# A change to a kernel

A Trainium2 kernel in raw Bass. Each change is traced through the code before it is run; then its result is given, and at the end why.

## The inputs

From the reference program:

~~~python
D_MODEL = 1024
BATCH = 1
SEQ = 512
DEPTH = 1
CHUNK = 64
D_MIX = D_MODEL
D_SSM = D_MIX // 2
D_ATT = D_MIX - D_SSM
SSM_GROUP = 16
N_SSM_GROUPS = D_SSM // SSM_GROUP
SSM_STATE = 64
HEAD_DIM = 64
N_HEADS = D_ATT // HEAD_DIM
LEFT_CHUNKS = 8
BAND = (LEFT_CHUNKS + 1) * CHUNK
MAX_REL = 128
D_FF = -(-8 * D_MODEL // (3 * 256)) * 256
D_IN = D_SSM + 3 * D_ATT
EPS = 1e-6
DT_MIN = 1e-3
DT_MAX = 1e-1
DEPTH_2 = 4
N_MIXERS = 3
SB_HEAD_DIM = 128
SB_HEADS = D_MODEL // SB_HEAD_DIM
DIFF_HALF_DIM = 128
DIFF_HEADS = D_MODEL // (2 * DIFF_HALF_DIM)
MEM_HEAD_DIM = 64
MEM_HEADS = 4
MEM_LEN = 256
MEM_WIDTH = MEM_HEADS * MEM_HEAD_DIM
MIX_WIDTH = D_MODEL
IN_WIDTH = 3 * MIX_WIDTH + MEM_WIDTH
OUT_IN_WIDTH = MIX_WIDTH + MEM_WIDTH
CONV_WIDTH = 3
D_FF_2 = -(-8 * D_MODEL // (3 * 256)) * 256
BLOCK_Q = 128
N_DIFF = (DEPTH_2 + 1) // 3
N_CONV = DEPTH_2 // 3
NORM_EPS = 1e-6
HEAD_NORM_EPS = 1e-5
LAMBDA_STD = 0.1
_drawn_inputs = setup_inputs
def setup_inputs(seed=0):
    out = dict(first_inputs(seed))
    for name, value in second_inputs(seed + 1).items():
        if name != "x":
            out[name + "_2"] = value
    return out
def setup_inputs(seed=0):
    import zlib
    import numpy as np
    out = dict(_drawn_inputs(seed))
    spreads = {}
    factors = {'ssm_lam_re': 8.0,
     'ssm_b_glu': 6.737,
     'lam_k1_2': 8.0,
     'g_diff_head_2': 4.678,
     'g_mem_2': 8.0,
     'g_final_2': 2.741}
    for name, (base, spread) in spreads.items():
        noise = np.random.default_rng([zlib.crc32(name.encode()), seed]).standard_normal(out[name].shape)
        drawn = base * np.exp(spread * noise) if base else spread * noise
        out[name] = __import__('jax').numpy.asarray(drawn.astype(out[name].dtype))
    for name, factor in factors.items():
        out[name] = (out[name] * factor).astype(out[name].dtype)
    return out
~~~

## The kernel

This version passes the check below. Parts that the changes do not touch are left out, as marked.

~~~python
import math
from contextlib import ExitStack
import concourse.bass as bass
from concourse import mybir
F32 = mybir.dt.float32
F32R = mybir.dt.float32r
ALU = mybir.AluOpType
ACT = mybir.ActivationFunctionType
AX = mybir.AxisListType
P = 128
T = 512
TT = T // P
# ... lines 13 to 15 left out
KF = FF // P
DS = 512
GRP, HG, NS = 32, 16, 64
# ... lines 19 to 22 left out
NH2, DH2 = 8, 128
MEM, MH, MD = 256, 4, 64
WIN2 = 3 * D + MH * MD
KO = (D + MH * MD) // P
BANK = 512
UNIT = 2048
# ... lines 29 to 38 left out
ZK = {0: 0, 1: 512, 3: 896, 2: 1024}
ZQ = {0: 0, 2: 128, 3: 512, 1: 1024}
ZW = 1280
def wk(j):
    return T - P * j
def wq(i):
    return P * (i + 1)
# ... lines 46 to 64 left out
DZ = [20, 28, 36, 48]
def at_slot(table, s, after=0):
    return [h for h, n in enumerate(table) if n is not None and n + after == s]
# ... lines 68 to 85 left out
def build(nc, A, out, ext_dram):
    with ExitStack() as ctx:
        sems = {}
        def S(name):
            if name not in sems:
                sems[name] = ctx.enter_context(nc.semaphore(name))
            return sems[name]
        top = [1152]
        def at(name, offset, shape, dt=F32):
            return nc.alloc_sbuf_tensor_at(name, shape, dt, offset=offset)
# ... lines 96 to 103 left out
        A0 = place(KF * 2 * T * 4)
# ... lines 105 to 206 left out
        ps = ctx.enter_context(nc.psum_tensor("ps", [P, 8 * BANK], F32))
        def bank(b, w=BANK, off=0):
            return ps[:, b * BANK + off:b * BANK + off + w]
# ... lines 210 to 248 left out
        acc_free = S("acc_free")
# ... lines 250 to 265 left out
        def g_in(l):
            return G_L0 + sum(evictions(m) + 22 for m in range(l))
        def g_gu(l):
            return g_in(l) + evictions(l)
        def evicted(n, half):
            return n + 1 if n < 2 else 2 + 2 * (n - 2) + half + 1
# ... lines 272 to 290 left out
        pw_re = at("pw_re", A0 + 61440, [P, ST, 5])
        pw_neg = at("pw_neg", A0 + 61760, [P, ST, 5])
        pc_re = at("pc_re", A0 + 62080, [P, ST, 4])
        pc_im = at("pc_im", A0 + 62336, [P, ST, 4])
# ... lines 295 to 298 left out
        pbuf = [at(f"pbuf{i}", H0 + 5120 * i, [P, ZW]) for i in range(2)]
        ptb = [at(f"ptb{i}", H0 + 10240 + 6144 * i, [P, ZW]) for i in range(2)]
# ... lines 301 to 303 left out
        yg = at("yg", H0 + 24576, [P, 4, T])
        gh = at("gh", A0, [P, 4, T], F32R)
        gl = at("gl", A0 + 8192, [P, 4, T], F32R)
        sig = at("sig", H0 + 16384, [P, 4, T])
        qp = [at(f"qp{i}", QKV2 + 12288 * i, [P, 2, T]) for i in range(2)]
        kp = [at(f"kp{i}", QKV2 + 12288 * i + 4096, [P, 2, T]) for i in range(2)]
        vp = [at(f"vp{i}", QKV2 + 12288 * i + 8192, [P, TT, 256]) for i in range(2)]
        TMP = QKV2 + 24576
        rest = at("rest", TMP, [P, ZW + 8])
        stick = at("stick", TMP + 5152, [P, ZW])
# ... lines 314 to 320 stand in the diff
        dneg = at("dneg", SQB0, [P, T])
        dist = at("dist", SQB0 + 2048, [P, T])
        mp = [at(f"mp{i}", A0 + (4 + 2 * i) * 2 * T * 4, [P, 4, MEM]) for i in range(2)]
        mt = at("mt", A0 + 5 * 2 * T * 4, [P, 2, T])
        cv = at("cv", SQB0, [P, T + 2])
        cy = [at(f"cy{i}", US0 + 2048 * i, [P, T]) for i in range(2)]
        def bc(ap2, n):
            m = ap2.shape[1]
            return ap2.rearrange("p (a m) -> p a m", a=1).broadcast_to([P, n, m])
        def bcl(ap2, n):
# ... lines 331 to 336 left out
        def _(sp):
# ... lines 338 to 344 left out
            def load(slot, kn, cn, src, need):
                dst = raw[:, slot, 0:kn * cn].rearrange("p (k n) -> p k n", n=cn)
                if need is not None:
                    sp.wait_ge(lo_made, need)
                sp.dma_start(dst, src).then_inc(loaded[slot], 16)
# ... lines 350 to 370 left out
            for half in range(2):
                dst = raw[:, 0, UNIT // 2 * half:UNIT // 2 * half + UNIT // 2].rearrange("p (k n) -> p k n", n=256)
                sp.dma_start(dst, w_in1[:, 4 * half:4 * half + 4, 0:256]).then_inc(loaded[0] if half else S("half_loaded"), 16)
            sp.dma_start(xtok[:, :, 512:1024], x_rows[:, :, 512:1024]).then_inc(S("x_part2"), 16)
            load(1, KD, 256, w_in1[:, :, 256:512], None)
            def small(dst, src):
                n_small[0] += 1
                sp.dma_start(dst, src).then_inc(S("small_loaded"), 16)
# ... lines 379 to 409 left out
            rows = bass.AP(tensor=ext_dram.tensor, offset=0, ap=[[640, NH1], [0, P], [1, 639]])
            sp.dma_start(skew[:, :, 0:639], rows).then_inc(S("skewed"), 16)
# ... lines 412 to 414 left out
            def bias(h):
                if h >= 2:
                    sp.wait_ge(S("a1_s"), 4 * (h - 1))
                else:
                    sp.wait_ge(acc_free, 6)
# ... lines 420 to 463 left out
        def _(pool):
# ... lines 465 to 473 left out
            g.affine_select(out=ident[:, :], in_=ident[:, :], compare_op=ALU.not_equal, fill=1.0,
                            base=0, pattern=[[-1, P]], channel_multiplier=1).then_inc(const_ready, 1)
            g.affine_select(out=mask[:, :], in_=mask[:, :], compare_op=ALU.is_gt, fill=0.0,
                            base=0, pattern=[[-1, P]], channel_multiplier=1).then_inc(const_ready, 1)
            g.affine_select(out=upper[:, :], in_=upper[:, :], compare_op=ALU.is_gt, fill=1.0,
                            base=0, pattern=[[-1, P]], channel_multiplier=1).then_inc(const_ready, 1)
# ... lines 480 to 559 left out
            for r, o in ((0, pc_re), (1, pc_im)):
                link(g.tensor_tensor(t1, pw_re[:, :, 0:4], bcl(pr(12 + r), 4), ALU.mult))
                link(g.tensor_tensor(t2, pw_neg[:, :, 0:4], bcl(pr(13 - r), 4), ALU.mult))
                g.tensor_tensor(o[:, :, :], t1, t2, ALU.subtract if r else ALU.add).then_inc(S("pc_ready"), 1)
# ... lines 564 to 571 left out
            for n in range(4):
# ... lines 573 to 577 left out
                if n == 1:
# ... lines 579 to 581 left out
                    pool.wait_ge(acc_free, 6)
# ... lines 583 to 591 left out
        def _(act):
# ... lines 593 to 779 left out
            def small_vectors():
# ... lines 781 to 785 left out
                for r in range(2):
                    src = bank(5 + r).rearrange("p (i g h) -> p i g h", i=ST, g=2)
                    for gi in range(2):
                        rows = slice(NS * gi, NS * gi + NS)
                        a.activation(cc[rows, r, :, :], src[rows, :, gi, :], ACT.Copy).then_inc(S("cols_ready"), 1)
# ... lines 791 to 827 left out
            def tap_rows(half):
                act.wait_ge(S("k_added"), half + 1)
                taps = bank(4, 2 * BANK).rearrange("p (i n) -> p i n", i=8)
                for q in range(4):
                    rows = slice(32 * (3 - q), 32 * (3 - q) + 32)
                    a.activation(tm[rows, 8 * half:8 * half + 8, 32 * q:P], taps[rows, :, 0:P - 32 * q], ACT.Copy).then_inc(S("t_rows"), 1)
            def probs_out(h):
# ... lines 835 to 837 left out
                a.activation(ptb[h % 2][:, :], bank(3, ZW), ACT.Copy).then_inc(S("a1_pt"), 1)
# ... lines 839 to 950 left out
            def memory_exp(l, h, src):
                m = MH * l + h
                act.wait_ge(S("m_ngm"), m + 1)
                if m >= 2:
                    act.wait_ge(S("m_tr"), m - 1)
# ... lines 956 to 958 left out
            def memory_turned(l, h, b):
                m = MH * l + h
                act.wait_ge(S("m_tr"), m + 1)
                if m:
                    act.wait_ge(S("m_pv"), m)
                a.activation(mt[:, :, :], ps[:, b * BANK:(b + 2) * BANK].rearrange("p (a n) -> p a n", a=2),
                             ACT.Copy).then_inc(S("m_pt"), 1)
            def memory_high(l, f):
                act.wait_ge(S("m_pv"), MH * l + 2 * f + 2)
# ... lines 968 to 975 left out
            def memory_slot(l, s):
                for h in at_slot(MZ, s):
                    memory_exp(l, h, bank(6, 2 * BANK))
                for h in at_slot(MTR, s):
                    memory_turned(l, h, 0)
                for h in at_slot(MPV, s, 1):
                    if h % 2:
                        memory_high(l, h // 2)
            def stick_slot(idx, s):
                for h in at_slot(KQK, s):
                    n, l = NH2 * idx + h, 3 * idx
                    act.wait_ge(acc_free, g_in(l) + evicted(2 + 3 * (h // 2), h % 2))
                    if n:
                        act.wait_ge(S("k_z"), n)
                    for m, b in enumerate((qp, kp)):
                        a.activation(qk_hi[:, m, :], b[h // 2 % 2][:, h % 2, :], ACT.Copy).then_inc(S("qk_hi"), 1)
                for h in at_slot(KZ, s):
                    act.wait_ge(S("k_z"), NH2 * idx + h + 1)
                    a.activation(rest[:, 0:ZW], ps[:, 0:ZW], ACT.Sigmoid, scale=-1.0).then_inc(S("k_sigmoid"), 1)
                    a.activation(stick[:, :], ps[:, 0:ZW], ACT.Sigmoid).then_inc(S("k_sigmoid"), 1)
                for h in at_slot(KPV, s, 1):
                    act.wait_ge(S("k_o"), NH2 * idx + h + 1)
                    a.activation(act2[:, h, 0, :], bank(3), ACT.Copy).then_inc(mix_hi, 1)
                for h in at_slot(KTURN, s):
                    n = NH2 * idx + h
                    act.wait_ge(S("k_tr"), n + 1)
                    if n:
                        act.wait_ge(S("k_o"), n)
                    a.activation(sticks_t[:, :], ps[:, 0:ZW], ACT.Copy).then_inc(S("k_at"), 1)
            def differential_slot(s):
                if s == DZ[0]:
# ... lines 1007 to 1012 stand in the diff
                            z = dp[c][:, ZQ[i]:ZQ[i] + wq(i)]
                            a.activation(z, z, ACT.Exp, bias=ngm[:, c, i:i + 1],
                                         accum_out=sums[:, c, i:i + 1]).then_inc(S("d_exp"), 1)
                for hd in at_slot(DZ, s, 5):
# ... lines 1017 to 1023 stand in the diff
                        a.activation(osq[d][:, :], bank(6 + d), ACT.Square).then_inc(S("d_sq"), 1)
                for hd in at_slot(DZ, s, 7):
                    act.wait_ge(S("d_ssum"), hd + 1)
                    if hd:
                        act.wait_ge(S("d_on"), 2 * hd)
                    a.activation(ors[:, :], bank(3), ACT.Sqrt, bias=hepsc[:, :], scale=1.0 / 256).then_inc(S("d_sd"), 1)
                for hd in at_slot(DZ, s, 8):
                    for d in range(2):
                        act.wait_ge(S("d_on"), 2 * hd + d + 1)
# ... lines 1033 to 1081 left out
        def _(dve):
# ... lines 1083 to 1088 left out
            def low(u, i=0, per=0):
# ... lines 1090 to 1097 left out
                v.tensor_tensor(wlo[:, u % 2, 0:n], raw[:, u % 2, 0:n], whi[:, u % 2, 0:n].bitcast(F32),
                                ALU.subtract).then_inc(lo_made, 1)
# ... lines 1100 to 1102 left out
            def residual(r, wait, src, mode, before={}, after={}, flush=(), amid={}):
                def finish(t):
                    if has_h(r):
                        hn = KD * h_index(r) + t
                        dve.wait_ge(h_hi, hn + 1)
                        v.scalar_tensor_tensor(out=hl[:, t, :], in0=x[:, t, :], scalar=col(gain_col(r) + t),
                                               in1=hh[:, t, :].bitcast(F32), op0=ALU.mult,
                                               op1=ALU.subtract).then_inc(h_ready, 1)
# ... lines 1111 to 1157 left out
            def corner_low(form, p, slot, count):
                dve.wait_ge(form_hi, count)
                q = place_of(form, p)
                v.tensor_tensor(blocks_of(wl8[:, q, :]), corner(slot, form), blocks_of(wh8[:, q, :]).bitcast(F32),
                                ALU.subtract).then_inc(form_lo, 1)
            def odd_low(p, slot, odd, count):
                dve.wait_ge(form_hi, count)
                q = places_of("A12", "A22", p, odd)
                v.tensor_tensor(blocks_of_two(wl8[:, q, :]), odd_corners(slot, p), blocks_of_two(wh8[:, q, :]).bitcast(F32),
                                ALU.subtract).then_inc(lo_made, 1)
            def sums_low(p, count):
                dve.wait_ge(form_hi, count)
                q = places_of("S2", "S4", p)
                v.tensor_tensor(wl8[:, q, :], stmp[:, 2:4, :], wh8[:, q, :].bitcast(F32), ALU.subtract).then_inc(form_lo, 1)
            def sum_low(form, p, count):
                dve.wait_ge(form_hi, count)
                q = place_of(form, p)
                v.tensor_tensor(wl8[:, q, :], stmp[:, temp_of(form, p), :], wh8[:, q, :].bitcast(F32),
                                ALU.subtract).then_inc(form_lo, 1)
# ... lines 1177 to 1196 left out
            def finish(s, i, g):
                src = banks_of[:, two_banks(ABANK[g], BBANK[g]), :]
                if g:
                    dve.wait_ge(silu_done, at_turn(i, 1, 11 * s + 2))
                    v.tensor_tensor(tiles_of_pair(i), src, gs[:, :, :], ALU.mult).then_inc(acc_free, 1)
                else:
                    v.tensor_tensor(gs[:, :, :], src, rs2[:, :, :], ALU.mult).then_inc(acc_free, 1)
# ... lines 1204 to 1229 left out
            def act_low(s, d):
# ... lines 1231 to 1233 left out
                v.tensor_tensor(ringl[d % 2][:, 0:n, :], actr[:, t:t + n, :], ringh[d % 2][:, 0:n, :].bitcast(F32),
                                ALU.subtract).then_inc(ffn_lo, 1)
# ... lines 1236 to 1245 left out
            def swiglu(s, u0, gc, r):
                p = u0 % 2
                def gate_out(i):
                    dve.wait_ge(unit_used, u0 + 2 * i + 1)
                    v.tensor_tensor(gs[:, :, :], ps[:, 4 * BANK:6 * BANK].rearrange("p (a n) -> p a n", a=2),
                                    bc(rstd[:, :], 2), ALU.mult).then_inc(acc_free, 1)
                def up_out(i):
                    dve.wait_ge(unit_used, u0 + 2 * i + 2)
                    v.tensor_tensor(us[:, :, :], ps[:, 6 * BANK:8 * BANK].rearrange("p (a n) -> p a n", a=2),
                                    bc(rstd[:, :], 2), ALU.mult).then_inc(acc_free, 1)
                def gated(i):
                    dve.wait_ge(silu_done, 11 * s + i + 1)
                    dve.wait_ge(acc_free, gc + 2 * i + 2)
# ... lines 1259 to 1267 left out
                v.tensor_tensor(t1, b11, b12, ALU.subtract).then_inc(sum_made, 1)
                v.tensor_tensor(t3, b22, b12, ALU.subtract).then_inc(sum_made, 1)
                dve.wait_ge(sum_made, 58 * s + 1)
                v.scalar_tensor_tensor(out=t2, in0=b22, scalar=-1.0, in1=t1, op0=ALU.mult, op1=ALU.subtract).then_inc(sum_made, 1)
                dve.wait_ge(sum_made, 58 * s + 3)
                v.scalar_tensor_tensor(out=t4, in0=t2, scalar=-1.0, in1=b21, op0=ALU.mult, op1=ALU.subtract).then_inc(sum_made, 1)
# ... lines 1274 to 1276 left out
                for k in range(4):
                    t = (0, 2, 1, 3)[k]
                    dve.wait_ge(ffn_hi, 26 * s + KD + k + 1)
                    v.tensor_tensor(tl[t][:, :, :], traw[:, t, :, :], th[t][:, :, :].bitcast(F32), ALU.subtract).then_inc(ffn_lo, 1)
                dve.wait_ge(ffn_hi, 26 * s + 13)
                v.tensor_tensor(a0l[:, :], actr[:, 0, :], a0h[:, :].bitcast(F32), ALU.subtract).then_inc(ffn_lo, 1)
# ... lines 1283 to 1379 left out
            def input_matrix():
                dve.wait_ge(S("pool_set"), 12)
                for r in range(2):
# ... lines 1383 to 1388 left out
                    for gi in range(2):
                        rows = slice(NS * gi, NS * gi + NS)
# ... lines 1391 to 1393 left out
            def output_matrix(half):
                tiles = slice(8 * half, 8 * half + 8)
                for r in range(2):
# ... lines 1397 to 1402 left out
                    for gi in range(2):
                        rows = slice(NS * gi, NS * gi + NS)
                        v.tensor_tensor(cl[rows, tiles, r, :, gi, :], p1[rows], p2[rows],
                                        ALU.subtract if r else ALU.add).then_inc(S("cl_ready"), 1)
# ... lines 1407 to 1424 left out
            def gather(n):
                dve.wait_ge(S("ssm_t"), 14 * n + 4)
                v.tensor_tensor(s1[:, :], s1[:, :], s2[:, :], ALU.add).then_inc(S("ssm_t"), 1)
                v.tensor_tensor(s3[:, :], s3[:, :], s4[:, :], ALU.subtract).then_inc(S("ssm_t"), 1)
                scan(n, 0)
            def state(n, r):
                dve.wait_ge(S("ssm_t"), 14 * n + 10 + 3 * r)
                p1, p2 = (t[:, :].rearrange("p (i c) -> p i c", i=4)[:, :, 0:NC - 1] for t in (s1, s3))
                v.tensor_tensor(st[r][:, n % 2, :, 1:NC], p1, p2, ALU.add if r else ALU.subtract).then_inc(S("ssm_t"), 1)
# ... lines 1434 to 1472 left out
            for u in range(8):
                if u < 6:
                    dve.wait_ge(unit_used, u + 1)
                    src = ps[:, 2 * BANK * (u % 2):2 * BANK * (u % 2) + 2 * BANK]
                    if u < 2:
                        phases = uf[:, 2 * u:2 * u + 2, :].rearrange("p a (s c) -> p a c s", s=4)
                        row = rstd[:, :].rearrange("p (a c s) -> p a c s", a=1, s=4).broadcast_to([P, 2, NC, 4])
                        v.tensor_tensor(phases, src.rearrange("p (a c s) -> p a c s", a=2, s=4), row, ALU.mult).then_inc(acc_free, 1)
                    elif u < 4:
                        v.scalar_tensor_tensor(out=q1[:, 2 * (u % 2):2 * (u % 2) + 2, :], in0=src.rearrange("p (a n) -> p a n", a=2),
                                               scalar=DH1 ** -0.5, in1=bc(rstd[:, :], 2), op0=ALU.mult,
                                               op1=ALU.mult).then_inc(acc_free, 1)
                    else:
                        v.tensor_tensor(k1[:, 2 * (u % 2):2 * (u % 2) + 2, :], src.rearrange("p (a n) -> p a n", a=2),
                                        bc(rstd[:, :], 2), ALU.mult).then_inc(acc_free, 1)
# ... lines 1488 to 1564 left out
            def att_low(c):
                dve.wait_ge(mix_hi, c + 1)
                v.tensor_tensor(act2[:, 4 + c, 1, :], ya[:, c, :], act2[:, 4 + c, 0, :].bitcast(F32), ALU.subtract).then_inc(mix_ready, 1)
            def gelu_low(c):
                dve.wait_ge(S("gelu_hi"), c + 1)
                v.tensor_tensor(gl[:, c, :], yg[:, c, :], gh[:, c, :].bitcast(F32), ALU.subtract).then_inc(S("gelu_lo"), 1)
# ... lines 1571 to 1597 left out
            for c in range(4):
                dve.wait_ge(mix_hi, 4 + c + 1)
                hi, lo = (act2[:, c, k, :].rearrange("p (c t) -> p t c", t=4) for k in range(2))
                v.tensor_tensor(lo, yg[:, c, :].rearrange("p (t c) -> p t c", t=4), hi.bitcast(F32), ALU.subtract).then_inc(mix_ready, 1)
# ... lines 1602 to 1615 left out
            def memory_low_halves(ks):
                for k in ks:
                    dve.wait_ge(S("mem_hi"), k + 1)
                    v.scalar_tensor_tensor(out=ml[:, k, :], in0=bank(k % 4, MEM), scalar=col(C_MEM + k),
                                           in1=mh[:, k, :].bitcast(F32), op0=ALU.mult, op1=ALU.subtract).then_inc(S("mem_ready"), 1)
# ... lines 1621 to 1634 left out
            def mix_low(slot, src, n):
                dve.wait_ge(mix_hi, n + 1)
                v.tensor_tensor(act2[:, slot, 1, :], src, act2[:, slot, 0, :].bitcast(F32), ALU.subtract).then_inc(mix_ready, 1)
            def memory_max(l, h, src):
                m = MH * l + h
# ... lines 1640 to 1642 left out
            def memory_scale(l, h):
                dve.wait_ge(S("m_exp"), 4 * (MH * l + h + 1))
# ... lines 1645 to 1654 left out
            def memory_slot(l, s):
                for h in at_slot(MZ, s):
                    memory_max(l, h, bank(6, 2 * BANK))
                for h in at_slot(MZ, s, 1):
                    memory_scale(l, h)
                for h in at_slot(MPV, s, 2 if s < 19 else 1):
                    if h % 2:
                        memory_low(l, h // 2)
            def stick_slot(idx, m0, s):
                if s == KZ[0]:
# ... lines 1665 to 1671 stand in the diff
                    n = NH2 * idx + h
                    dve.wait_ge(S("k_sigmoid"), 2 * n + 1)
                    for b0, step in ((ZQ[0], 384), (ZQ[3] + 384, 256)):
                        d = bass.AP(tensor=rest[:, :].tensor, offset=b0, ap=[[ZW + 8, P], [step, 2], [1, P]])
                        v.tensor_tensor(d, d, bc(upper[:, :], 2), ALU.max).then_inc(S("k_step"), 1)
                    dve.wait_ge(S("k_step"), 9 * n + 2)
                    for i in range(4):
                        r = rest[:, ZQ[i]:ZQ[i] + wq(i)][:, ::-1]
                        v.tensor_tensor_scan(out=r, data0=r, data1=ones[:, 0:1].broadcast_to([P, wq(i)]), initial=1.0,
                                             op0=ALU.mult, op1=ALU.mult).then_inc(S("k_step"), 1)
                    dve.wait_ge(S("k_sigmoid"), 2 * n + 2)
                    for b0, step in ((ZQ[0], 384), (ZQ[3] + 384, 256)):
                        d = bass.AP(tensor=stick[:, :].tensor, offset=b0, ap=[[ZW, P], [step, 2], [1, P]])
                        v.tensor_tensor(d, d, bc(mask[:, :], 2), ALU.mult).then_inc(S("k_step"), 1)
                    dve.wait_ge(S("k_step"), 9 * n + 8)
                    v.tensor_tensor(stick[:, :], stick[:, :], rest[:, 1:ZW + 1], ALU.mult).then_inc(S("k_step"), 1)
                for h in at_slot(KPV, s, 2):
# ... lines 1689 to 1701 left out
            def differential_slot(m0, s):
                if s == DZ[0] - 2:
                    lambda_and_distance()
                for hd in at_slot(DZ, s, -1):
                    head_bias(hd)
                for c in range(2):
                    for hd in at_slot(DZ, s, c):
                        m = 2 * hd + c
                        dve.wait_ge(S("d_z"), m + 1)
                        if hd and c == 0:
                            dve.wait_ge(S("d_tr"), hd)
                        for i in range(4):
                            v.tensor_tensor(dp[c][:, ZQ[i]:ZQ[i] + wq(i)], ps[:, ZQ[i]:ZQ[i] + wq(i)],
                                            dbias[:, T - wq(i):T], ALU.add).then_inc(S("d_s"), 1)
                        for i in range(4):
                            dve.wait_ge(S("d_s"), 4 * m + i + 1)
# ... lines 1718 to 1723 stand in the diff
                    link(v.tensor_scalar(lam[:, 4:5], lam[:, 4:5], -LAMBDA_INIT, None, ALU.add))
                for hd in at_slot(DZ, s, 2):
                    dve.wait_ge(S("d_exp"), 8 * hd + 4)
                    link(v.reciprocal(rec[:, 0, :], sums[:, 0, :]))
                    for i in range(4):
                        z = dp[0][:, ZQ[i]:ZQ[i] + wq(i)]
                        v.tensor_scalar(z, z, rec[:, 0, i:i + 1], None, ALU.mult).then_inc(S("d_p"), 1)
                for hd in at_slot(DZ, s, 3):
                    dve.wait_ge(S("d_exp"), 8 * hd + 8)
                    link(v.reciprocal(rec[:, 1, :], sums[:, 1, :]))
                    link(v.tensor_scalar(rec[:, 1, :], rec[:, 1, :], lam[:, 4:5], None, ALU.mult))
                    for i in range(4):
                        z = slice(ZQ[i], ZQ[i] + wq(i))
# ... lines 1737 to 1739 left out
                for hd in at_slot(DZ, s, 7):
# ... lines 1741 to 1744 left out
                for hd in at_slot(DZ, s, 8):
# ... lines 1746 to 1750 left out
                for hd in at_slot(DZ, s, 9):
# ... lines 1752 to 1758 left out
            def conv_step(n):
# ... lines 1760 to 1762 left out
                if n in (3, 6, 9, 12):
                    dve.wait_ge(acc_free, g_in(2) + n + 1)
# ... lines 1765 to 1779 left out
            def out_pair(g, dst, scale=1.0):
                src = ps[:, 2 * BANK * (g % 2):2 * BANK * (g % 2) + 2 * BANK].rearrange("p (a n) -> p a n", a=2)
                v.scalar_tensor_tensor(out=dst, in0=src, scalar=scale, in1=bc(rstd[:, :], 2),
                                       op0=ALU.mult, op1=ALU.mult).then_inc(acc_free, 1)
            for l in range(NL):
# ... lines 1785 to 1800 left out
                else:
                    dve.wait_ge(unit_used, u0 + 2)
                    out_pair(1, qp[0][:, :, :], DH2 ** -0.5)
                    def out_half(n, half):
# ... lines 1805 to 1816 left out
                        ins.then_inc(acc_free, 1)
# ... lines 1818 to 1870 left out
        def _(pe):
            mm, tr = nc.tensor.matmul, nc.tensor.transpose
            def three(dst, wh, wl, xh, xl, first, last):
                mm(dst, wh, xh, start=first, stop=False, skip_group_check=True)
                mm(dst, wh, xl, start=False, stop=False, skip_group_check=True)
                return mm(dst, wl, xh, start=False, stop=last, skip_group_check=True)
# ... lines 1877 to 1889 left out
            def token_tiles(slot, par, th, tl, n=TT, step=256):
                for t in range(n):
                    dst = ps[:, 2 * BANK * par + step * t:2 * BANK * par + step * t + 256]
# ... lines 1893 to 1906 left out
            def norm_row(r, b=6):
                pe.wait_ge(rstd_ready, 3 * r + 2)
                if r:
                    pe.wait_ge(S("const_r"), 2)
                    mm(bank(b), negones[:, :], diag_hi[:, :], start=True, stop=False)
                    mm(bank(b), negones[:, :], diag_lo[:, :], start=False, stop=True).then_inc(S("rstd_row"), 1)
                else:
                    mm(bank(b), ones[:, :], sqacc[:, :], start=True, stop=True).then_inc(S("rstd_row"), 1)
# ... lines 1915 to 1937 left out
            def inputs_to_states(n):
                for r in range(2):
                    for j in range(4):
                        i = 4 * n + j
                        e = mm(bank((6 if n else 4) + r, NC, NC * j), bl[:, i, r, :], ut[:, i, :], start=True, stop=True,
                               skip_group_check=True)
# ... lines 1944 to 1956 left out
            def between(u, c):
# ... lines 1958 to 1971 left out
                if (u, c) == (3, 1):
                    pe.wait_ge(acc_free, 2)
# ... lines 1974 to 2025 left out
            for u in range(1, 8):
# ... lines 2027 to 2031 left out
                for c in range(2):
# ... lines 2033 to 2036 left out
                    else:
                        for t in (2 * c, 2 * c + 1):
                            dst = ps[:, 2 * BANK * (u % 2) + 256 * t:2 * BANK * (u % 2) + 256 * t + 256]
# ... lines 2040 to 2051 left out
            def outputs(n):
# ... lines 2053 to 2057 left out
                for j in range(4):
                    i, dst = 4 * n + j, bank(6, P, P * j)
                    mm(dst, ut[:, i, :], tm[:, i, :], start=True, stop=False, skip_group_check=True)
                    for r in range(2):
                        e = mm(dst, st[r][:, n % 2, j, :], cl[:, i, r, 1:5, :, :].rearrange("p s g h -> p (s g h)"), start=False, stop=r == 1,
                               skip_group_check=True)
# ... lines 2064 to 2094 left out
            def scores(h):
                f, rows = h // 2, slice(64 * (h % 2), 64 * (h % 2) + 64)
# ... lines 2097 to 2141 left out
            def half_ssum(n):
                pe.wait_ge(S("hn_sum"), 4 * (n + 1))
                mm(bank(4 * n), ones[:, :], hacc[:, :], start=True, stop=True).then_inc(S("hn_ssum"), 1)
# ... lines 2145 to 2195 left out
            def seven(s, u0, gc, i, j):
# ... lines 2197 to 2204 left out
                pe.wait_ge(acc_free, at_turn(i, 2, gc + 3 + j))
# ... lines 2206 to 2226 left out
            def swiglu(s, u0, gc, r):
                first_turn(r, u0, 4, 0)
                for j in range(2):
                    unit_ready(u0 + 2 + j)
                    pe.wait_ge(acc_free, gc + 1 + j)
# ... lines 2232 to 2239 left out
                def down(i):
                    for j in range(6):
                        d = 6 * i + j
                        slot = (u0 + 22 + j) % 2
                        if d == 0:
                            pe.wait_ge(acc_free, gc + 21)
# ... lines 2246 to 2248 left out
                        if d == 6:
                            pe.wait_ge(acc_free, gc + 22)
# ... lines 2251 to 2301 left out
            def memory_scores(l, m, b):
                f, a = divmod(m, 2)
                for i in range(2):
                    for r in range(2):
                        rows, t = slice(64 * r, 64 * r + 64), P * (2 * a + i)
# ... lines 2307 to 2309 left out
            def memory_turn(l, h, b):
                pe.wait_ge(S("m_p"), MH * l + h + 1)
# ... lines 2312 to 2314 left out
                e.then_inc(S("m_tr"), 1)
            def memory_values(l, m):
                f, a = divmod(m, 2)
                o = memory_bank(l, f) * BANK + 256 * a
                pe.wait_ge(S("m_pt"), MH * l + m + 1)
# ... lines 2320 to 2324 left out
                e.then_inc(S("m_pv"), 1)
# ... lines 2326 to 2332 left out
            def memory_slot(l, s):
                for h in at_slot(MPV, s):
                    if h == 0:
                        pe.wait_ge(acc_free, g_in(l) + 2)
                    memory_values(l, h)
                for h in at_slot(MZ, s):
                    if h:
                        pe.wait_ge(S("m_exp"), 4 * (MH * l + h))
                    else:
                        pe.wait_ge(acc_free, g_in(l) + 1)
                    memory_scores(l, h, 6)
                for h in at_slot(MTR, s):
                    if h:
                        pe.wait_ge(S("m_pt"), MH * l + h)
                    memory_turn(l, h, 0)
            def stick_slot(l, s):
                base, m0 = NH2 * (l // 3), 8 + 10 * l
                for h in at_slot(KPV, s):
                    pe.wait_ge(S("k_at"), base + h + 1)
                    if h:
                        pe.wait_ge(mix_ready, m0 + 2 + h)
                    pe.wait_ge(acc_free, g_in(l) + evicted(3 + 3 * (h // 2), 1))
                    for j in range(4):
                        e = mm(bank(3, T - P * j, P * j), vp[h // 2 % 2][:, j, P * (h % 2):P * (h % 2) + P],
                               sticks_t[:, ZK[j]:ZK[j] + wk(j)], start=j == 0, stop=j == 3, skip_group_check=True)
                    e.then_inc(S("k_o"), 1)
                for h in at_slot(KTURN, s):
                    pe.wait_ge(S("k_step"), 9 * (base + h + 1))
                    for j in (0, 1, 3, 2):
                        for i in range(j, 4):
                            o = ZK[j] + P * (i - j)
                            e = tr(ps[:, o:o + P], stick[:, ZQ[i] + P * j:ZQ[i] + P * j + P], ident[:, :])
                    e.then_inc(S("k_tr"), 1)
                for h in at_slot(KZ, s):
                    if h:
                        pe.wait_ge(S("k_at"), base + h)
                    else:
# ... lines 2370 to 2376 stand in the diff
                            three(dst, qk_hi[:, 0, rows], qk_lo[:, 0, rows], qk_hi[:, 1, 0:wq(i)], qk_lo[:, 1, 0:wq(i)], i != 2, True)
                            continue
                        e = mm(dst, q[:, h % 2, rows], k[:, h % 2, 0:wq(i)], start=True, stop=True, skip_group_check=True)
                    e.then_inc(S("k_z"), 1)
            def differential_slot(m0, s):
                g0 = g_in(1)
                if s == DZ[0] - 1:
                    pe.wait_ge(S("d_lam"), 2)
                    pe.wait_ge(mix_ready, m0 + 1)
                    mm(bank(3, 2), ones[:, :], lam[:, 0:2], start=True, stop=True).then_inc(S("d_lamsum"), 1)
                for hd in at_slot(DZ, s, 7):
                    pe.wait_ge(S("d_sq"), 3 * (hd + 1))
                    if hd:
                        pe.wait_ge(S("d_sd"), hd)
                    else:
# ... lines 2392 to 2405 stand in the diff
                    for j in (0, 1, 3, 2):
                        for i in range(j, 4):
                            o = ZK[j] + P * (i - j)
                            e = tr(ps[:, o:o + P], dp[0][:, ZQ[i] + P * j:ZQ[i] + P * j + P], ident[:, :])
                    e.then_inc(S("d_tr"), 1)
                for c in range(2):
                    for hd in at_slot(DZ, s, c):
                        m = 2 * hd + c
# ... lines 2414 to 2426 stand in the diff
                if l == 1:
                    differential_slot(8 + 10 * l, s)
                else:
                    stick_slot(l, s)
            def quarter(slot, stream, q):
                half = q // 2
                if stream == 2:
                    dst = bank(4 + half, 256, 256 * (q % 2))
                    for k in range(KD):
                        hs, ls = hh[:, k, P * q:P * q + P], hl[:, k, P * q:P * q + P]
                        w = slice(256 * k, 256 * k + 256)
                        mm(dst, hs, whi[:, slot, w], start=k == 0, stop=False, skip_group_check=True)
                        mm(dst, ls, whi[:, slot, w], start=False, stop=False, skip_group_check=True)
                        e = mm(dst, hs, wlo[:, slot, w], start=False, stop=k == KD - 1, skip_group_check=True)
                    return e
                for k in range(4 * (q % 2), 4 * (q % 2) + 4):
                    w = slice(256 * k + P * half, 256 * k + P * half + P)
                    e = three(bank(4 + half), whi[:, slot, w], wlo[:, slot, w], hh[:, k, :], hl[:, k, :], k == 0, k == KD - 1)
                return e
            for l in range(NL):
                u0, g0, m0, r = u_layer(l), g_in(l), 8 + 10 * l, 3 + 2 * l
# ... lines 2448 to 2450 left out
                for n in range(2, L_O):
                    unit_ready(u0 + n)
                    if l == 2:
                        pe.wait_ge(acc_free, g0 + n - 1)
# ... lines 2455 to 2457 left out
                    for q in range(4):
                        slot_step(l, 4 * n + q)
                        if n > 2 and q % 2 == 0:
                            pe.wait_ge(acc_free, g0 + evicted(n - 1, q // 2))
# ... lines 2462 to 2478 left out
                for j in range(2):
                    u = u0 + L_O + j
                    for c in range(2):
                        if l != 2:
                            slot_step(l, 4 * L_O + 2 * j + c)
                        if j == 0:
                            pe.wait_ge(acc_free, g0 + evictions(l) - 1 + c)
# ... lines 2486 to 2515 left out
            for t in range(TT):
                e = mm(bank(t, 1), sqb[:, squares(11, 7) % 2, P * t:P * t + P], ones[:, 0:1], start=False, stop=True,
                       skip_group_check=True)
# ... lines 2519 to 2527 left out
def kernel(**inputs):
# ... lines 2529 to 2539 left out
    ext_dram = nc.dram_tensor("bias_rows", (NH1, 640), _mybir.dt.float32, kind="Internal").ap()
# ... lines 2541 to 2543 left out
~~~

## The check

Each version is built for the chip and then run in the instruction-level simulator with its race detector on. The run must end, and the outputs must be finite and agree with the reference within bounds. A version can fail by a data race, a semaphore race, a deadlock, NaN or inf, wrong values, a read of memory that it has not written, or a refusal by the build. The simulator fills memory that was never written with NaN and refuses most reads of bytes that still belong to an earlier tile.

## Change 1, to the kernel above

~~~diff
--- before.py
+++ after.py
@@ -314,7 +314,15 @@
         sticks_t = at("sticks_t", TMP + 10272, [P, ZW])
         qk_hi, qk_lo = (at(f"qk_{n}", TMP + 15392 + 4096 * k, [P, 2, T], F32R) for k, n in enumerate(("hi", "lo")))
         dp = [at(f"dp{i}", TMP + 5120 * i, [P, ZW]) for i in range(2)]
-        dpt = at("dpt", TMP + 10240, [P, ZW])
+        DWIDE = ZK[3]
+        dpt_hi = at("dpt_hi", TMP + 10240, [P, DWIDE], F32R)
+        dpt = at("dpt", TMP + 10240 + 4 * DWIDE, [P, ZW - DWIDE])
+        LATE = [A0 + (4 + 2 * i) * 2 * T * 4 for i in range(2)]
+        dpt_lo = [at(f"dpt_lo{i}", LATE[i], [P, DWIDE], F32R) for i in range(2)]
+        dv_hi = [at(f"dv_hi{i}", LATE[i] + 3584, [P, 2, 256], F32R) for i in range(2)]
+        dv_lo = [at(f"dv_lo{i}", LATE[i] + 5632, [P, 2, 256], F32R) for i in range(2)]
+        dqk_hi, dqk_lo = ([at(f"dqk_{n}{c}", (LATE[1], TMP + 5120)[c] + 4096 * k, [P, 2, T], F32R) for c in range(2)]
+                          for k, n in enumerate(("hi", "lo")))
         osq = [at(f"osq{i}", TMP + 15360 + 2048 * i, [P, T]) for i in range(2)]
         ors = at("ors", TMP + 19456, [P, T])
         dbias = at("dbias", TMP + 21504, [P, T])
@@ -1007,6 +1015,22 @@
                     act.wait_ge(S("d_lamsum"), 1)
                     a.activation(lam[:, 2:4], bank(3, 2), ACT.Exp).then_inc(S("d_lamexp"), 1)
                 for c in range(2):
+                    for hd in at_slot(DZ, s, c - 2):
+                        act.wait_ge(acc_free, g_in(1) + evicted(2 + 3 * hd, c))
+                        act.wait_ge(S("m_tr"), 2 * MH)
+                        if hd:
+                            act.wait_ge(S("d_pv"), hd)
+                        for m, b in enumerate((qp, kp)):
+                            a.activation(dqk_hi[c][:, m, :], b[hd % 2][:, c, :], ACT.Copy).then_inc(S("qk_hi"), 1)
+                for hd in at_slot(DZ, s, 4):
+                    act.wait_ge(acc_free, g_in(1) + evicted(3 + 3 * hd, 0))
+                    act.wait_ge(S("m_pv"), 2 * MH)
+                    if hd:
+                        act.wait_ge(S("d_pv"), hd)
+                    if hd == 3:
+                        act.wait_ge(S("d_z"), 2 * hd + 1)
+                    a.activation(dv_hi[hd // 3][:, :, :], vp[hd % 2][:, 0:2, :], ACT.Copy).then_inc(S("dv_hi"), 1)
+                for c in range(2):
                     for hd in at_slot(DZ, s, 1 + c):
                         act.wait_ge(S("d_ngm"), 2 * hd + c + 1)
                         for i in range(4):
@@ -1017,7 +1041,8 @@
                     act.wait_ge(S("d_tr"), hd + 1)
                     if hd:
                         act.wait_ge(S("d_pv"), hd)
-                    a.activation(dpt[:, :], ps[:, 0:ZW], ACT.Copy).then_inc(S("d_pt"), 1)
+                    a.activation(dpt[:, :], ps[:, DWIDE:ZW], ACT.Copy).then_inc(S("d_pt"), 1)
+                    a.activation(dpt_hi[:, :], ps[:, 0:DWIDE], ACT.Copy).then_inc(S("d_pt"), 1)
                 for hd in at_slot(DZ, s, 6):
                     act.wait_ge(S("d_pv"), hd + 1)
                     for d in range(2):
@@ -1665,7 +1690,7 @@
                     link(v.memset(rest[:, ZW:ZW + 8], 1.0))
                 for h in at_slot(KQK, s):
                     for m, b in enumerate((qp, kp)):
-                        dve.wait_ge(S("qk_hi"), 2 * (NH2 * idx + h) + m + 1)
+                        dve.wait_ge(S("qk_hi"), 2 * (2 * NH2 * idx + h) + m + 1)
                         v.tensor_tensor(qk_lo[:, m, :], b[h // 2 % 2][:, h % 2, :], qk_hi[:, m, :].bitcast(F32),
                                         ALU.subtract).then_inc(S("qk_lo"), 1)
                 for h in at_slot(KZ, s, 1):
@@ -1718,6 +1743,19 @@
                             v.tensor_reduce(mx[:, c, i:i + 1], dp[c][:, ZQ[i]:ZQ[i] + wq(i)], AX.X, ALU.max).then_inc(S("d_mx"), 1)
                         dve.wait_ge(S("d_mx"), 4 * (m + 1))
                         v.tensor_scalar(ngm[:, c, :], mx[:, c, :], -1.0, None, ALU.mult).then_inc(S("d_ngm"), 1)
+                for c in range(2):
+                    for hd in at_slot(DZ, s, c - 2):
+                        for m, b in enumerate((qp, kp)):
+                            dve.wait_ge(S("qk_hi"), 2 * (NH2 + 2 * hd + c) + m + 1)
+                            v.tensor_tensor(dqk_lo[c][:, m, :], b[hd % 2][:, c, :], dqk_hi[c][:, m, :].bitcast(F32),
+                                            ALU.subtract).then_inc(S("qk_lo"), 1)
+                for hd in at_slot(DZ, s, 4):
+                    dve.wait_ge(S("dv_hi"), hd + 1)
+                    v.tensor_tensor(dv_lo[hd // 3][:, :, :], vp[hd % 2][:, 0:2, :], dv_hi[hd // 3][:, :, :].bitcast(F32),
+                                    ALU.subtract).then_inc(S("dv_lo"), 1)
+                for hd in at_slot(DZ, s, 5):
+                    dve.wait_ge(S("d_pt"), 2 * hd + 2)
+                    v.tensor_tensor(dpt_lo[hd // 3][:, :], ps[:, 0:DWIDE], dpt_hi[:, :].bitcast(F32), ALU.subtract).then_inc(S("d_ptl"), 1)
                 if s == DZ[0] + 1:
                     dve.wait_ge(S("d_lamexp"), 1)
                     link(v.tensor_tensor(lam[:, 4:5], lam[:, 3:4], lam[:, 2:3], ALU.subtract))
@@ -2370,7 +2408,7 @@
                         pe.wait_ge(mix_ready, m0 + 2)
                     pe.wait_ge(acc_free, g_in(l) + evicted(2 + 3 * (h // 2), h % 2))
                     q, k = qp[h // 2 % 2], kp[h // 2 % 2]
-                    pe.wait_ge(S("qk_lo"), 2 * (base + h + 1))
+                    pe.wait_ge(S("qk_lo"), 2 * (2 * base + h + 1))
                     for i in (0, 2, 3, 1):
                         dst, rows = ps[:, ZQ[i]:ZQ[i] + wq(i)], slice(P * i, P * i + P)
                         if i > 1:
@@ -2392,14 +2430,21 @@
                         pe.wait_ge(S("d_lamexp"), 1)
                     mm(bank(3), ones[:, :], osq[0][:, :], start=True, stop=True).then_inc(S("d_ssum"), 1)
                 for hd in at_slot(DZ, s, 6):
-                    pe.wait_ge(S("d_pt"), hd + 1)
+                    pe.wait_ge(S("d_pt"), 2 * (hd + 1))
+                    pe.wait_ge(S("d_ptl"), hd + 1)
+                    pe.wait_ge(S("dv_lo"), hd + 1)
                     if hd:
                         pe.wait_ge(S("d_on"), 2 * hd)
                     pe.wait_ge(acc_free, g0 + evicted(3 + 3 * hd, 1))
+                    b = hd // 3
                     for d in range(2):
                         for j in range(4):
-                            e = mm(bank(6 + d, T - P * j, P * j), vp[hd % 2][:, j, P * d:P * d + P],
-                                   dpt[:, ZK[j]:ZK[j] + wk(j)], start=j == 0, stop=j == 3, skip_group_check=True)
+                            dst, keys, cs = bank(6 + d, T - P * j, P * j), slice(ZK[j], ZK[j] + wk(j)), slice(P * d, P * d + P)
+                            if j < 2:
+                                three(dst, dv_hi[b][:, j, cs], dv_lo[b][:, j, cs], dpt_hi[:, keys], dpt_lo[b][:, keys], j == 0, False)
+                                continue
+                            e = mm(dst, vp[hd % 2][:, j, cs], dpt[:, ZK[j] - DWIDE:ZK[j] - DWIDE + wk(j)],
+                                   start=False, stop=j == 3, skip_group_check=True)
                     e.then_inc(S("d_pv"), 1)
                 for hd in at_slot(DZ, s, 5):
                     pe.wait_ge(S("d_p"), 8 * (hd + 1))
@@ -2414,13 +2459,19 @@
                         if c:
                             pe.wait_ge(S("d_s"), 4 * m)
                         elif hd:
-                            pe.wait_ge(S("d_pt"), hd)
+                            pe.wait_ge(S("d_pt"), 2 * hd)
+                            pe.wait_ge(S("d_ptl"), hd)
                         else:
                             pe.wait_ge(mix_ready, m0 + 2)
                         pe.wait_ge(acc_free, g0 + evicted(2 + 3 * hd, c))
+                        pe.wait_ge(S("qk_lo"), 2 * (NH2 + m + 1))
                         for i in (0, 2, 3, 1):
-                            e = mm(ps[:, ZQ[i]:ZQ[i] + wq(i)], qp[hd % 2][:, c, P * i:P * i + P], kp[hd % 2][:, c, 0:wq(i)],
-                                   start=i != 2, stop=True, skip_group_check=True)
+                            dst, rows = ps[:, ZQ[i]:ZQ[i] + wq(i)], slice(P * i, P * i + P)
+                            if i > 1:
+                                three(dst, dqk_hi[c][:, 0, rows], dqk_lo[c][:, 0, rows], dqk_hi[c][:, 1, 0:wq(i)],
+                                      dqk_lo[c][:, 1, 0:wq(i)], i != 2, True)
+                                continue
+                            e = mm(dst, qp[hd % 2][:, c, rows], kp[hd % 2][:, c, 0:wq(i)], start=True, stop=True, skip_group_check=True)
                         e.then_inc(S("d_z"), 1)
             def slot_step(l, s):
                 memory_slot(l, s)
~~~

### Trace

1. The diff by hunk.
- Buffers: `dpt` splits into `dpt_hi` (896 columns, F32R) and `dpt` (384 columns). New `dpt_lo`, `dv_hi`, `dv_lo` lie at `LATE[0]` = A0+16384 and `LATE[1]` = A0+24576. `dqk_hi/lo[0]` lie at `LATE[1]`, `dqk_hi/lo[1]` at TMP+5120.
- ACT: copies into `dqk_hi` at slots DZ-2 and DZ-1 (`qk_hi`), and into `dv_hi` at DZ+4 (`dv_hi`). The `dpt` copy becomes two copies (`d_pt` rises by 2 per head).
- DVE: the stick wait on `qk_hi` is rescaled; `dqk_lo`, `dv_lo`, `dpt_lo` are added (`qk_lo`, `dv_lo`, `d_ptl`).
- PE: the stick wait on `qk_lo` is rescaled; PV uses `three` for j<2; the scores use `three` for i>1.

2. Do the byte ranges fit? `dpt_hi` spans TMP+10240 to TMP+13824 and `dpt` TMP+13824 to TMP+15360, where `osq[0]` begins. The key columns are j=0 at 0..512, j=1 at 512..896, j=3 at `896-896`=0..128, and j=2 at 128..384. All lie inside. `dpt_lo` is 3584 bytes, `dv_hi` 3584..5632 and `dv_lo` 5632..7680, all below 8192.

3. Do the counts agree? Stick idx 0 makes 8 heads × 2 = 16 increments of `qk_hi`. The differential layer makes 4×2×2 = 16 more, with thresholds `2*(8+2*hd+c)+m+1` running from 17 to 32. Stick idx 1 starts at `2*(2*8+h)` = 32. `qk_lo` matches: `2*(NH2+m+1)` runs from 18 to 32, and `2*(2*base+h+1)` starts at 34 for l=3. `d_pt` waits of `2*hd+2`, `2*(hd+1)` and `2*hd` match two increments per head.

4. Does `dqk[1]` collide with `dp[1]` and `dpt_hi`? It spans TMP+5120 to TMP+13312, over both. For hd≥1, ACT first waits `d_pv >= hd`. That PV waited for `d_pt` and `d_ptl`, so the previous head's readers are finished. In the same head, DVE writes `dp[1]` only after `d_z >= m+1`, when PE has read `dqk[1]`. `dpt_hi` is written after `d_tr`, later still on PE, and matmuls complete in program order (the Trainium skill's "TensorE: Matmul & The Clock Gate"). The overlap is ordered.

5. Does the LATE space collide with `mp` and `mt`? `dqk[0]` lies over `mp[1]`; ACT waits `m_tr >= 2*MH` = 8, so layer 1's last turn has read it. `dv_hi[0]` reaches into `mt`; ACT waits `m_pv >= 8`. For hd=3, `dv_hi[1]` lies over `dqk[0]`, and `d_z >= 7` covers m=6, its last reader. Which `act2` slots each head's output takes is in lines left out.

6. Are the new operands legal? `dpt_lo` reads one PSUM input (`ps[:, 0:DWIDE]`) and one SBUF input, and writes SBUF. The two `d_pt` copies precede it through `d_pt >= 2*hd+2`, so no bank is read by two engines at once there. PE's next scores wait for both `d_pt` and `d_ptl`.

7. Are `qp` and `kp` ready when the early copies ask for them, and can the engines reach that point? The copies wait `acc_free, g_in(1) + evicted(2 + 3 * hd, c)` at slots DZ-2+c. A unit n holds slots 4n to 4n+3, by `slot_step(l, 4 * n + q)`.
- hd=0: slots 18 and 19 belong to n=4. Unit 2 is needed: evicted(2,0)=3 and evicted(2,1)=4. Its quarters ended with slot 11. This closes.
- hd=1: slots 26 and 27 belong to n=6. Unit 5 is needed, evicted(5,1)=10. Its quarters ended with slot 23. This closes.
- hd=2: slots 34 and 35 belong to n=8, and the unit needed is 8 itself. evicted(8,0)=15 and evicted(8,1)=16.

8. Take hd=2, c=1 at slot 35, which is n=8, q=3. When can eviction 16 happen? For a stream other than 2, `quarter` puts half `q // 2` into `bank(4 + half)` over q=2 and q=3, with the stop at `k == KD - 1`, reached only for q=3. PE's loop runs `slot_step(l, 4 * n + q)`, then the `acc_free` wait that guards the bank, so the quarter for q=3 is issued behind `slot_step(1, 35)`. Eviction 16 therefore needs PE to finish slot 35 first.

9. What does PE wait for in slot 35? `at_slot(DZ, 35, 7)` gives hd=1, since 28+7=35: `pe.wait_ge(S("d_sq"), 3 * (hd + 1))`, which is 6. ACT supplies two per head, the squares `osq[d]` for d in 0 and 1. The matmul reads `osq[0]` only, so the third increment must mark the sum of the two squares. DVE has a section `for hd in at_slot(DZ, s, 7)`, whose four body lines are left out; its place fits that sum. No printed line of another engine makes the increment.

10. What precedes that section on DVE in slot 35? The new loop, with c=1, hd=2: `dve.wait_ge(S("qk_hi"), 2 * (NH2 + 2 * hd + c) + m + 1)`, which is 2*13+1 = 27. ACT makes increment 27 only after `act.wait_ge(acc_free, g_in(1) + 16)`. The chain is:
- DVE in slot 35 waits for `qk_hi` 27 from ACT;
- ACT in slot 35 waits for eviction 16;
- eviction 16 is DVE's own `out_half`, and it needs PE's quarter (8,3);
- PE reaches that quarter only past `d_sq >= 6`, and the missing increment is behind DVE's blocked wait.

11. Could the unseen position of `out_half(8, 1)` on DVE break the cycle? Placed after DVE's slot 35, it is directly behind the blocked wait. Placed before slot 35, it waits for the PE quarter, which waits for DVE's slot-7 sum, also later on DVE; the unchanged kernel would then already hang. So it follows slot 35, given step 9's reading. Even if the third `d_sq` came from elsewhere, any place after slot 35 closes the cycle alone.

12. Did the old code avoid this? Its wait for evicted(8,1) stood on PE in slot 37, after quarter (8,3) was issued, and DVE's wait on that score also stood in slot 37, so eviction 16 could come before it. The move to DZ-1 put the wait before the producer.

13. Does hd=3 repeat it? Slots 46 and 47 belong to n=11, and unit 2+9=11 is needed. In slot 47, evicted(11,1)=22 needs the quarter issued after PE's slot 47, while DVE in slot 47 waits for `qk_hi`. The wait has the same shape, with no DZ+7 step in that slot, so it rests on `out_half` placement alone. `dv_hi` for hd=2 at slot 40 needs evicted(9,0), whose quarters ended with slot 37, and closes. hd=3 at slot 52 needs evicted(12,0), with quarters at slots 48 and 49, and closes.

14. Weighing: space, counts, overlaps and operands hold as printed. The finding is a circular wait in slot 35 of layer 1 among DVE, ACT and PE, independent of timing. What remains unseen is the body of DVE's DZ+7 section and the place of `out_half`; the printed `d_sq` target of 3 per head supports both readings. The forecast is a deadlock at head 2's second half.

Verdict before the run: it deadlocks (chance of passing: 6 in 100).

### Result

The version deadlocked.

~~~text
DeadlockException: Deadlock detected!
simulate(): machine quiescent with 9 timeline(s) still parked — deadlock:
  Core 0: ACT waits for DVE, DVE waits for ACT.
  The program has branches, so an instruction said to be still to come may never run.
  Core 0: ACT is stuck at I-2874 (EventSemaphore, just before kernel.py:1024): acc_free (Sem105) is 89 and must be >= 90. DVE I-6394 (TensorScalarPtr, kernel.py:1852) would add 1, but comes 5 instructions after I-6385, where DVE is stuck; 75 more instructions would add to it.
  Core 0: DVE is stuck at I-6385 (TensorTensor, kernel.py:1750): qk_hi (Sem206) is 26 and must be >= 27. ACT I-2875 (Activation, kernel.py:1024) would add 1, but comes 1 instruction after I-2874, where ACT is stuck; 21 more instructions would add to it.
  Core 0: PL is stuck at I-22541 (EventSemaphore, just after kernel.py:585): barrier_Pool_Activation_PE_DVE_SP_gather (Sem96) is 0 and must be >= 4. SP I-22538 (Drain, just after kernel.py:460) would add 1, but comes 200 instructions after I-22580, where SP is stuck; 3 more instructions would add to it.
  Core 0: PE is stuck at I-15143 (EventSemaphore, just before kernel.py:2431): d_sq (Sem220) is 5 and must be >= 6. ACT I-2909 (Activation, kernel.py:1049) would add 1, but comes 26 instructions after I-2874, where ACT is stuck; 6 more instructions w
~~~

## Trying a fix

Steps 8 to 11 found it: ACT's `acc_free` 90 is eviction 16, DVE's `qk_hi` 27 is head 2's c=1, PE's `d_sq` stands at 5. Step 13's head 3 repeats it. Splitting after `out_half`, one slot later, cures both; the message is cut during PE's entry.

~~~diff
--- before.py
+++ after.py
@@ -1016,5 +1016,5 @@
                     a.activation(lam[:, 2:4], bank(3, 2), ACT.Exp).then_inc(S("d_lamexp"), 1)
                 for c in range(2):
-                    for hd in at_slot(DZ, s, c - 2):
+                    for hd in at_slot(DZ, s, c - 1):
                         act.wait_ge(acc_free, g_in(1) + evicted(2 + 3 * hd, c))
                         act.wait_ge(S("m_tr"), 2 * MH)
@@ -1745,5 +1745,5 @@
                         v.tensor_scalar(ngm[:, c, :], mx[:, c, :], -1.0, None, ALU.mult).then_inc(S("d_ngm"), 1)
                 for c in range(2):
-                    for hd in at_slot(DZ, s, c - 2):
+                    for hd in at_slot(DZ, s, c - 1):
                         for m, b in enumerate((qp, kp)):
                             dve.wait_ge(S("qk_hi"), 2 * (NH2 + 2 * hd + c) + m + 1)
~~~

c=1 is now split in slots 36 and 48. `out_half` lies five DVE instructions behind the blocked one, before slot 36's eight score instructions, so eviction 16 can precede the wait. Counts keep their order, space is unchanged, and PE reads c=0 at DZ and c=1 at DZ+1, after each split. Heads 2 and 3 were not reached in full, so a race or wait hidden there remains the main risk. Chance of passing: 84 in 100.

The patched version passed the check.

The run confirms that the cycle is gone and no second fault shows in the simulator; the patched version was not run on a chip. The patch cures the fault and keeps every high and low split. It gives up one slot of lead for both halves, though only c=1 was circular: c=0 needs evictions 15 and 21, whose quarters end with slots 33 and 45. Neither hunk was tested alone. The try counts eight score instructions in slot 36 on DVE; the printed code has nine, four sums, four maxima and the negation, and its argument is unchanged.

## Why change 1 failed

Each engine passes its waits in stream order, so two engines that each wait for an increment behind the other's wait never move. The rule comes from the code and the message.

In the kernel before the change, head 2's c=1 scores waited for eviction 16 on PE in slot 37, and PE's bank guard for unit 9 waited for it in slot 38; both come after the quarter.

A chip would hang too: the code's semaphore waits are circular whatever the timing (not run).

The trace in hindsight. The forecast was right, and step 10 decided it. Steps 8 and 12 hold as well.

Step 11 rested on the left-out place of `out_half`; the message settles it for unit 8. Step 9's reading that DVE makes the third `d_sq` increment rested on left-out lines. The value 5 fits it, but the truncated message names only ACT I-2909, so it stays likely. The DVE–ACT cycle does not need it.

Step 13's repeat at hd=3, slot 47, was never reached. In the patched version that wait stands in slot 48, and the run passed it.

To carry over. When a change adds a wait or moves one to an earlier slot of a software pipeline, name the increment it needs and the engine that makes it. Check that nothing which that increment needs, in front of it on its engine's stream or through another engine, waits for work behind the new wait. Here that means computing for each head which unit's eviction is needed, with most care where the slot is that unit's last quarter.
